# A change to a kernel

A Trainium2 kernel in raw Bass. Each change is traced through the code before it is run; then its result is given, and at the end why.

## The inputs

From the reference program:

~~~python
D_MODEL = 1024
BATCH = 1
SEQ = 128
DEPTH = 2
DEC_BATCH = 1
DEC_SEQ = 256
PAST_LEN = 128
GRID_W = 64
HEAD_DIM = 64
N_Q_HEADS = 8
N_KV_HEADS = 2
GROUP = N_Q_HEADS // N_KV_HEADS
ATT_W = N_Q_HEADS * HEAD_DIM
KV_W = N_KV_HEADS * HEAD_DIM
N_FREQ = HEAD_DIM // 4
ROPE_THETA = 10000.0
CONV_W = 512
POOL_W = 512
POOL_SIZES = (2, 4, 8, 16)
POOL_GROUPS = 4
POOL_GC = POOL_W // POOL_GROUPS
N_BRANCH = 4
BRANCH_W = 512
D_FF = -(-(8 * D_MODEL) // (3 * 256)) * 256
BLOCK = 128
WINDOW = 128
EPS = 1e-6
NEG = -1e30
kernel_name = "hybrid_diffusion_prefix_trunk_step"
_drawn_inputs = setup_inputs
def setup_inputs(seed: int = 0) -> dict:
    key = jax.random.key(seed)
    ks = jax.random.split(key, 32)
    n = lambda k, s, sc: jax.random.normal(k, s, jnp.float32) * sc
    n_in = 2 * ATT_W + 4 * KV_W + 3 * CONV_W + POOL_W + N_BRANCH * D_MODEL
    cshape = (DEC_BATCH, DEPTH, PAST_LEN, N_KV_HEADS, HEAD_DIM)
    return {
        'x_prompt': n(ks[0], (BATCH, SEQ, D_MODEL), 1.0),
        'x_sample': n(ks[1], (DEC_BATCH, DEC_SEQ, D_MODEL), 1.0),
        'cache_k_attn': n(ks[2], cshape, 1.0),
        'cache_v_attn': n(ks[3], cshape, 1.0),
        'cache_k_win': n(ks[4], cshape, 1.0),
        'cache_v_win': n(ks[5], cshape, 1.0),
        'c': n(ks[6], (DEC_BATCH, D_MODEL), 1.0),
        'c_ctx': n(ks[7], (D_MODEL,), 1.0),
        'w_mod': n(ks[8], (DEPTH, D_MODEL, 6 * D_MODEL), 0.5 * D_MODEL ** -0.5),
        'b_mod': n(ks[9], (DEPTH, 6 * D_MODEL), 0.01),
        'g_mix': 1.0 + n(ks[10], (DEPTH, D_MODEL), 0.02),
        'g_ffn': 1.0 + n(ks[11], (DEPTH, D_MODEL), 0.02),
        'w_in': n(ks[12], (DEPTH, D_MODEL, n_in), D_MODEL ** -0.5),
        'gq_attn': 1.0 + n(ks[13], (DEPTH, HEAD_DIM), 0.02),
        'gk_attn': 1.0 + n(ks[14], (DEPTH, HEAD_DIM), 0.02),
        'gq_win': 1.0 + n(ks[15], (DEPTH, HEAD_DIM), 0.02),
        'gk_win': 1.0 + n(ks[16], (DEPTH, HEAD_DIM), 0.02),
        'sink_win': n(ks[17], (DEPTH, N_Q_HEADS), 0.5),
        'conv_w': n(ks[18], (DEPTH, 3, CONV_W), 3 ** -0.5),
        'pool_w': n(ks[19], (DEPTH, POOL_GROUPS, POOL_GC, POOL_GC), POOL_GC ** -0.5),
        'pool_scale': 1.0 + n(ks[20], (DEPTH, POOL_W), 0.1),
        'w_branch': n(ks[21], (DEPTH, N_BRANCH, BRANCH_W, D_MODEL), BRANCH_W ** -0.5),
        'w_out': n(ks[22], (DEPTH, D_MODEL, D_MODEL), D_MODEL ** -0.5),
        'w_gate_up': n(ks[23], (DEPTH, D_MODEL, 2 * D_FF), D_MODEL ** -0.5),
        'w_down': n(ks[24], (DEPTH, D_FF, D_MODEL), D_FF ** -0.5),
    }
def setup_inputs(seed=0):
    import zlib
    import numpy as np
    out = dict(_drawn_inputs(seed))
    spreads = {}
    factors = {'cache_k_attn': 6.536,
     'cache_v_attn': 5.238,
     'cache_k_win': 5.266,
     'cache_v_win': 4.307,
     'b_mod': 3.164,
     'g_mix': 2.835,
     'g_ffn': 7.342,
     'gq_attn': 8.0,
     'gk_attn': 2.848,
     'gq_win': 8.0,
     'gk_win': 2.725,
     'sink_win': 8.0,
     'pool_scale': 2.87}
    for name, (base, spread) in spreads.items():
        noise = np.random.default_rng([zlib.crc32(name.encode()), seed]).standard_normal(out[name].shape)
        drawn = base * np.exp(spread * noise) if base else spread * noise
        out[name] = __import__('jax').numpy.asarray(drawn.astype(out[name].dtype))
    for name, factor in factors.items():
        out[name] = (out[name] * factor).astype(out[name].dtype)
    return out
~~~

## The kernel

This version passes the check below. Parts that the changes do not touch are left out, as marked.

~~~python
from contextlib import ExitStack
import numpy as np
import concourse.bass as bass
import concourse.mybir as mybir
P = 128
F32 = mybir.dt.float32
F32R = mybir.dt.float32r
ALU = mybir.AluOpType
ACT = mybir.ActivationFunctionType
AXX = mybir.AxisListType.X
DEPTH = 2
D = 1024
DC = D // P
T_LAT, T_CTX = 256, 128
T = T_LAT + T_CTX
TT = T // P
# ... lines 17 to 37 left out
RING = 4
# ... lines 39 to 45 left out
K_ID, K_PERM, K_HEAD, K_MEAN = 0, 128, 256, 258
# ... lines 47 to 76 left out
AHEAD = ("load", "mod", "sel", "cond_next", "load_next", "dot_next", "load_tail_next")
# ... lines 78 to 83 left out
def plan():
# ... lines 85 to 99 left out
        for half in range(2):
# ... lines 101 to 117 left out
    base = {}
    for n, u in enumerate(units):
        base.setdefault(u["kind"], n)
    U = len(units)
    hooks = [[] for _ in range(U)]
# ... lines 123 to 130 left out
    for i, at in reversed(list(enumerate((6, 7, 7, 7, 8, 9, 10, 11, 12, 13)))):
# ... lines 132 to 154 left out
    n_attn = range(P0, base["gate"] + 32)
    weight = sum(units[n]["K"] for n in n_attn)
    done = k = 0
    mid = [[] for _ in range(U)]
    for n in n_attn:
        for where in (mid, hooks):
# ... lines 161 to 166 left out
    for x, at in enumerate((2, 4, 6, 8, 10, 12)):
        hooks[AC + at - 2].insert(0, ("load", x))
        hooks[AC + at].append(("mod", x))
        hooks[AC + at + 1].insert(0, ("sel", x))
    hooks[base["out"]] += [("load_late", x) for x in range(4)]
    F = base["a"]
    hooks[F + 3].append(("cond_next", 0))
    for x in range(2):
        hooks[F + 3].append(("load_next", x))
    for x in range(4):
        hooks[F + 5 + 2 * x].append(("dot_next", x))
        hooks[F + 5 + 2 * x].append(("load_next", x + 2))
    for x in range(16, 20):
        hooks[F + 5 + 2 * x].append(("dot_next", x))
        hooks[F + 5 + 2 * x].append(("load_next", x + 2))
    for x in range(20, DOTS):
        at = base["down"] + 1 + 2 * (x - 20)
        hooks[at].append(("dot_next", x))
# ... lines 185 to 190 stand in the diff
    return units, slab_of, hooks, mid, base, last_unit
UNITS, SLABS, HOOKS, MID, BASE, LAST_UNIT = plan()
U, S = len(UNITS), len(SLABS)
N_Q, N_P, N_G = 0, BASE["u"], BASE["gate"]
N_AC, N_O = N_G + 32, BASE["out"]
N_F, N_D = BASE["a"], BASE["down"]
assert U % RING == 0 and S % RING == 0
class Signal:
    def __init__(self, sem, per_layer, before=0, step=1):
        self.sem, self.per_layer, self.before, self.step = sem, per_layer, before, step
    def __call__(self, l, k):
        return self.sem, (l * self.per_layer + (k + self.before + 1)) * self.step
class Steps:
    def __init__(self, sem, sizes, name):
        self.sem, self.sizes, self.name = sem, sizes, name
# ... lines 206 to 210 left out
    def enter(self, what, i):
        self.marks.append((what, self.n, self.offset))
        self.offset = self.offset + i * self.sizes.get((self.name, what), 1)
    def leave(self, times):
        what, n, offset = self.marks.pop()
# ... lines 216 to 218 left out
def program(nc, io, sizes):
    with ExitStack() as ctx:
        base = (nc.sbuf_base + 63) // 64 * 64
        top = base
        def place(name, shape, dt=F32, at=None):
            nonlocal top
            size = (2 if dt == mybir.dt.bfloat16 else 4) * int(np.prod(shape[1:]))
            size = (size + 31) // 32 * 32
            if at is None:
                at, top = top, top + size
            place.end = at + size
            return nc.alloc_sbuf_tensor_at(name, shape, dt, offset=at)
        raw = place("raw", [P, RING, SLAB])
        w_hi = place("w_hi", [P, RING, DC * P], F32R)
        w_lo = place("w_lo", [P, RING, DC * P], F32R)
# ... lines 234 to 239 stand in the diff
        f_hi = place("f_hi", [P, FC, T], F32R)
        f_lo = place("f_lo", [P, FC, T], F32R)
        br_hi = place("br_hi", [P, 16, T], F32R, at=G)
        br_lo = place("br_lo", [P, 16, T], F32R, at=G + 16 * T * 4)
# ... lines 244 to 248 left out
        assert place.end <= top
# ... lines 250 to 265 left out
        assert place.end <= top, (place.end, top)
        nx = place("nx", [P, 4, T], at=Z)
        nf = place("nf", [P, 4, T], at=place.end)
        tok = place("tok", [P, TT, D], at=G)
# ... lines 270 to 325 left out
        ident = const[:, K_ID:K_ID + P]
        def psum(name, shape):
            return ctx.enter_context(nc.psum_tensor(name, shape, F32))
        bank = psum("bank", [P, RING, 512])
        sc = psum("sc", [P, 2, 512])
        tr = psum("tr", [P, 2, 512])
        def signal(name, per_layer, before=0, step=1):
            return Signal(ctx.enter_context(nc.semaphore(name)), per_layer, before, step)
# ... lines 334 to 361 left out
        turned = signal("turned", 0)
# ... lines 363 to 418 left out
        merge_begun = signal("merge_begun", 8)
        merge_product = signal("merge_product", 24)
        merged_split = signal("merged_split", 8)
        x_ready = signal("x_ready", 16, before=8)
# ... lines 423 to 429 stand in the diff
        q_rs_ready = signal("q_rs_ready", 10)
        x_summed = signal("x_summed", 14, before=7)
        pads_zeroed = signal("pads_zeroed", 2)
        merge_done = signal("merge_done", 24)
# ... lines 434 to 443 left out
        y_stored = signal("y_stored", 0, step=16)
        block = ctx.enter_context(nc.Block())
        def load_vector(engine, k):
            rows = [
                (V_BMOD, 48, io["b_mod"]), (V_GMIX, 8, io["g_mix"]), (V_GFFN, 8, io["g_ffn"]),
                (V_CONV, 12, io["conv_w"]), (V_PSC, 4, io["pool_scale"]),
            ]
            if k < 5:
                r, n, src = rows[k]
                src = src.rearrange("l a (k p) -> (a k) l p", p=P) if k == 3 else src.rearrange("l (k p) -> k l p", p=P)
                engine.dma_start(vec_raw[r:r + n, :, :], src).then_inc(vectors_in.sem, 16)
            elif k < 9:
                g = k - 5
                src = io[("gq_attn", "gk_attn", "gq_win", "gk_win")[g]].unsqueeze(1).unsqueeze(0)
                engine.dma_start(vec_raw[V_GAIN + g:V_GAIN + g + 1, :, :].rearrange("a l (r c) -> a l r c", r=2),
                                 src.broadcast_to([1, DEPTH, 2, HD])).then_inc(vectors_in.sem, 16)
            else:
                src = io["sink_win"].rearrange("l h -> (l h)").unsqueeze(0)
                engine.dma_start(sink[:, :, :].rearrange("p l h -> p (l h)"), src.broadcast_to([P, DEPTH * NQ]))\
                    .then_inc(vectors_in.sem, 16)
        tail_bank = [sc[:, 0, :], sc[:, 1, :], tr[:, 1, :]]
        tail_slab = [tail_h0[:, :], tail_h1[:, :], tail_w[:, :]]
        tail_row = [next_row[:, 0, :], next_row[:, 1, :], mod_row[:, 0, :]]
        start_bank = [bank[:, 3, :], tr[:, 1, :], sc[:, 0, :], sc[:, 1, :]]
# ... lines 468 to 475 left out
        def attended(to, i):
            m, cs, t = attention_step(i)
            return to[:, 8 + 4 * m + cs[0]:9 + 4 * m + cs[-1], P * t:P * t + P]
        def attn_bank(i):
            n = len(attention_step(i)[1])
            return tr[:, 0, 512 - P * n:512].rearrange("p (c q) -> p c q", c=n)
        def sums_of(w):
            return (ps_a, ps_b)[(w.bit_length() - 2) % 2]
        def mod_index(i, it):
            return i + it * 6
        late_bank = [sc[:, 0, :], sc[:, 1, :], tr[:, 1, :], bank[:, (N_F + 3) % RING, :]]
# ... lines 487 to 498 stand in the diff
                        hook(l, what, i, it)
        def load_chunk(engine, to, l, chunk, done):
            engine.dma_start(to, io["w_mod_t"][l, chunk].rearrange("a p k -> p (a k)")).then_inc(done, 16)
        def load_mod(engine, w, l, columns, done):
            src = io["w_mod"][l].rearrange("(k p) c -> p k c", p=P)
            to = w.rearrange("p (k c) -> p k c", k=DC)
            for k in (slice(4, 8), slice(0, 4)):
                engine.dma_start(to[:, k, :], src[:, k, columns]).then_inc(done, 16)
        def weights_of(n, to):
            u = UNITS[n]
            K, j, slot = u["K"], u["part"], u["slab"] % RING
            if u["shape"] == "pair":
                dst = to[:, n % RING, :].rearrange("p (k g c) -> p k g c", k=DC, g=2)
                return dst, raw[:, slot, :].rearrange("p (k g i c) -> p k g i c", k=DC, g=2, i=2)[:, :, :, j, :]
            dst = to[:, n % RING, 0:K * P].rearrange("p (k c) -> p k c", k=K)
            return dst, raw[:, slot, 0:K * 2 * P].rearrange("p (k c) -> p k c", k=K)[:, :, P * j:P * j + P]
        @block.sync
        def _(sp):
            def slab(l, s, it=0, per=0):
                slot = s % RING
                layer = l % DEPTH if s < 2 and not isinstance(l, int) else l
                before, wrap = (s - RING) % S, U if s < RING else 0
                sp.wait_ge(*lo_ready(l, LAST_UNIT[before] - wrap + it * (2 * per)))
                dst, done = raw[:, slot, :], slab_in[slot].sem
                def load(to, rows):
                    sp.dma_start(to, rows).then_inc(done, 16)
                def rows_of(w, c0, stride=0, K=DC, k0=0):
                    c = bass.ds(c0 + it * stride, 256) if per else slice(c0, c0 + 256)
                    to = dst[:, 0:K * 256].rearrange("p (k c) -> p k c", k=K)
                    rows = w.rearrange("(k p) c -> p k c", p=P)
# ... lines 529 to 533 left out
                elif what[0] == "pair":
                    w = io["w_in"][layer].rearrange("(k p) c -> p k c", p=P)
                    to = dst.rearrange("p (k g c) -> p k g c", k=DC, g=2)
# ... lines 537 to 540 left out
                elif what[0] == "heads":
                    to = dst[:, 0:4 * 256].rearrange("p (k c) -> p k c", k=4)
# ... lines 543 to 549 left out
                else:
                    _, s4, k0, K = what
                    rows_of(io["w_down"][l], 256 * s4, K=K, k0=k0)
            sp.dma_start(const[:, 0:NK_FIRST], io["const"][:, 0:NK_FIRST]).then_inc(loaded.sem, 16)
            sp.dma_start(c_raw[0:DC, :], io["c"].rearrange("a (k p) -> (a k) p", p=P)).then_inc(loaded.sem, 16)
            sp.dma_start(c_raw[DC:2 * DC, :], io["c_ctx"].rearrange("(k p) -> k p", p=P)).then_inc(loaded.sem, 16)
            for k in range(10):
                load_vector(sp, k)
            for k in range(8):
# ... lines 559 to 561 left out
                if k >= 6:
                    sp.wait_ge(*start_sum(0, k - 6))
                g = start_group(k)
                load_mod(sp, start_slot(k), 0, slice(256 * g, 256 * g + 256), start_in[k % 6].sem)
            sp.dma_start(const[:, NK_FIRST:], io["const"][:, NK_FIRST:]).then_inc(loaded_all.sem, 16)
            sp.wait_ge(*cond_row_ready(0, 0))
            sp.dma_start(cond_row.rearrange("c (k p) -> (c k) p", p=P), cond_sg[:, 1, :]).then_inc(cond_stored.sem, 16)
# ... lines 569 to 572 left out
            with sp.Fori(0, DEPTH) as l:
                for s in range(2, a0):
                    if s == stores:
                        for m, name in enumerate(("attn", "win")):
                            sp.wait_ge(*k_out_ready(l, m))
                            sp.dma_start(io["k_" + name][0, l].rearrange("t h c -> t (h c)"), k_out[:, m, :])\
                                .then_inc(kv_stored.sem, 16)
                            sp.wait_ge(*v_ready(l, m))
                            sp.dma_start(io["v_" + name][0, l].rearrange("t h c -> t (h c)"), vals[:, m, TT, :])\
                                .then_inc(kv_stored.sem, 16)
                    slab(l, s)
                with sp.Fori(0, 2) as it:
# ... lines 585 to 588 left out
                with sp.Fori(0, 5) as it:
                    for s in range(f1, f1 + 4):
                        slab(l, s, it, 4)
                for s in range(d0, S):
                    slab(l, s)
# ... lines 594 to 606 stand in the diff
                K = UNITS[n]["K"]
                a = slice(k * P, k * P + P)
                return w_hi[:, n % RING, a], w_lo[:, n % RING, a]
            def product(out, w, r, start, stop):
                pe.matmul(out, w[1], r[0], start=start, stop=False)
                pe.matmul(out, w[0], r[1], start=False, stop=False)
                return pe.matmul(out, w[0], r[0], start=False, stop=stop)
            def right_operand(n, k, it):
# ... lines 615 to 624 left out
                if kind == "down":
                    return f_hi[:, u["k0"] + k, :], f_lo[:, u["k0"] + k, :]
                return h_hi[:, k, :], h_lo[:, k, :]
            def out_bank(n):
                u = UNITS[n]
                b = (u["i"] % 4) if u["kind"] == "down" else n % RING
                return bank[:, b, 0:T]
            def unit(l, n, it=0, per=0):
                u = UNITS[n]
                pe.wait_ge(*lo_ready(l, n + it * per))
                first, last = u.get("first", True), u.get("last", True)
# ... lines 636 to 642 left out
            def three_units(l, n, chunk_ready, chunks=range(DC)):
                if chunks[0] == 0:
                    for m in range(n, n + 3):
                        pe.wait_ge(*lo_ready(l, m))
                for k in chunks:
# ... lines 648 to 652 left out
            def statistics(l, which):
                pe.wait_ge(*x_summed(l, 7 * which - 1))
                pe.wait_ge(*x_squared(l, 8 * which - 1))
                for t in range(TT):
                    part = slice(P * t, P * t + P)
                    pe.matmul(tr[:, 0, t:t + 1], x_acc[:, part], const[:, K_MEAN:K_MEAN + 1], start=True, stop=False)
                    ins = pe.matmul(tr[:, 0, t:t + 1], x_sq[:, 1, part], const[:, K_MEAN:K_MEAN + 1], start=False, stop=True)
                ins.then_inc(x_stat.sem, 1)
            def broadcast(l, which):
                pe.wait_ge(*x_rs_ready(l, which))
                for t in range(TT):
                    ins = pe.transpose(tr[:, 0, P * t:P * t + P], x_rs[:, t:t + 1].broadcast_to([P, P]), ident)
# ... lines 665 to 667 left out
                for k in range(DC):
                    j = k % 4
                    ins = pe.matmul(out[32 * j:32 * j + 32, 0:2 * P], cond[:, k, :], w[:, k, :], start=k < 4, stop=k >= 4)
                ins.then_inc(done, 1)
            def mod_turn(out, row, done):
# ... lines 673 to 678 stand in the diff
                    pe.wait_ge(*reader[b])
            def hook(l, what, i, it):
                if what == "mod":
                    f, slot = mod_index(i, it), i % 2
                    pe.wait_ge(*mod_in[slot](0, i // 2 + it * 3))
                    if i >= 2:
                        pe.wait_ge(*mod_ready(0, f - 2))
                    mod_matmul(sc[:, slot, :], mod_w[:, slot, :], mod_sum.sem)
                elif what == "sel":
                    pe.wait_ge(*mod_row_ready(0, mod_index(i, it)))
                    mod_turn(sc[:, i % 2, :], mod_row[:, i % 2, :], mod_col.sem)
                elif what == "stat":
                    pe.wait_ge(*q_copied(l, i))
                    claim(1)
                    for t in range(TT):
                        ins = pe.matmul(tr[:, 1, T_LAT + 2 * t:T_LAT + 2 * t + 2], q_sq[:, i % 2, P * t:P * t + P],
# ... lines 695 to 697 left out
                elif what == "rnorm":
                    pe.wait_ge(*q_rs_ready(l, i))
                    claim(0)
                    for t in range(TT):
                        for g in range(2):
                            c = 2 * t + g
                            ins = pe.matmul(tr[64 * g:64 * g + 64, 0, P * t:P * t + P],
                                            q_rs[:, i, c:c + 1].broadcast_to([P, 64]), ident, start=True, stop=True)
# ... lines 706 to 714 left out
                elif what == "kout":
                    pe.wait_ge(*k_ready(l, i))
                    claim(0)
                    pe.transpose(tr[:, 0, 0:P], q_mix[:, i, CTX], ident).then_inc(k_turned.sem, 1)
                    reader[0] = k_out_ready(l, i)
                elif what == "cache":
                    pe.wait_ge(*past_in(l, 0))
                    claim(0)
                    pe.transpose(tr[:, 0, 0:P], k_past[:, i, :], ident).then_inc(past_turned.sem, 1)
                    reader[0] = past_split(l, i)
                elif what == "scores":
# ... lines 726 to 730 left out
                    ks = slice(0, PAST + T_LAT) if t < 2 else slice(PAST + T_LAT, PAST + T)
                    nk = ks.stop - ks.start
                    for n, c in enumerate(cs):
                        for r, (q_, k_) in enumerate(((q_lo, k_hi[:, m, :]), (q_hi, k_lo[m]), (q_hi, k_hi[:, m, :]))):
                            for g in range(2):
                                a = slice(64 * g, 64 * g + 64)
                                ins = pe.matmul(sc[:, g, nk * n:nk * n + nk], q_[a, 4 * m + c, P * t:P * t + P], k_[a, ks],
                                                start=r == 0, stop=r == 2)
                    ins.then_inc(scores.sem, 1)
                elif what == "probsT":
# ... lines 741 to 743 left out
                    for g in range(2):
                        for b in range(3 if attention_step(i)[2] < 2 else 2):
                            ins = pe.transpose(tr[:, g, P * b:P * b + P], prob[:, i % 2, g, P * b:P * b + P], ident)
                    ins.then_inc(probs_turned.sem, 1)
                    reader[0] = reader[1] = probs_t_ready(l, i)
                elif what == "attn":
# ... lines 750 to 755 left out
                    tiles = (0, 1, 2) if t < 2 else (3,)
                    for n in range(len(cs)):
                        to = slice(512 - P * (len(cs) - n), 512 - P * (len(cs) - n) + P)
                        for b, v in enumerate(tiles):
                            for g in range(2):
# ... lines 761 to 766 stand in the diff
                    n = BASE["pv"] + 8 * (i // 2) + i % 2 + 1
                    pe.wait_ge(*lo_ready(l, n + 4))
                    for to, at in ((LAT, 16), (CTX, 32 + T_LAT)):
                        ins = pe.matmul(bank[:, n % RING, to], pw[:, i, :], pin[:, i % 2, at:at + to.stop - to.start],
# ... lines 771 to 777 stand in the diff
            for k in range(DC):
                if k >= RING:
                    pe.wait_ge(*x_ready(0, k - RING - 8))
                for t in range(TT):
                    ins = pe.transpose(bank[:, k % RING, P * t:P * t + P], tok[:, t, P * k:P * k + P], ident)
                ins.then_inc(turned.sem, 1)
            pe.transpose(tr[:, 1, 0:2 * DC], c_raw[:, :], const[0:2 * DC, K_ID:K_ID + 2 * DC]).then_inc(turned.sem, 1)
            pe.wait_ge(*vectors_in(0, 9))
            for l in range(DEPTH):
                if l:
                    pe.wait_ge(*evicted(0, 2 * l - 1))
                pe.transpose(tr[:, 0, P * l:P * l + NV], vec_raw[:, l, :], const[0:NV, K_ID:K_ID + NV])\
                    .then_inc(turned.sem, 1)
                pe.wait_ge(*evicted(0, 2 * l))
                pe.matmul(tr[:, 0, 256 + 4 * l:256 + 4 * l + 4], const[:, K_PERM:K_PERM + P],
                          vec_all[:, l, V_GAIN:V_GAIN + 4], start=True, stop=True).then_inc(turned.sem, 1)
            pe.wait_ge(*evicted(0, 2 * DEPTH - 1))
# ... lines 795 to 811 left out
            with pe.Fori(0, DEPTH) as l:
# ... lines 813 to 825 left out
                with pe.Fori(0, 2) as it:
                    for n in range(N_AC, N_AC + 16):
# ... lines 828 to 830 left out
                        after(l, n, it)
# ... lines 832 to 834 left out
                def late(x):
                    pe.wait_ge(*late_in[x](l, 0))
                    if x == 3:
                        pe.wait_ge(*x_ready(l, 7))
# ... lines 839 to 850 left out
                with pe.Fori(0, 4) as it:
                    for n in range(N_F + 4, N_F + 12):
                        unit(l, n, it, 8)
                        after(l, n, it)
                for n in range(N_F + 36, N_D):
                    unit(l, n)
                    after(l, n)
                for n in range(N_D, U):
# ... lines 859 to 864 stand in the diff
                        mod_matmul(tail_bank[x], tail_slab[x], tail_sum.sem)
                    tail(0)
                    tail(1)
                    statistics(l + 1, 0)
                    tail(2)
                    broadcast(l + 1, 0)
                    for j in range(3):
# ... lines 872 to 885 stand in the diff
                u = UNITS[n]
                s = u["slab"]
                act.wait_ge(*slab_in[s % RING](l, s // RING + it * (per // 2 // RING)))
                act.wait_ge(*unit_done(l, n - RING + it * per))
                to, src = weights_of(n, w_hi)
                act.copy(to, src).then_inc(hi_ready.sem, 1)
            def post(l, n, it=0, per=0):
                u = UNITS[n]
                kind, i = u["kind"], u["i"]
                ps = bank[:, n % RING, 0:T]
                if kind in ("out", "proj", "b", "gc"):
                    if kind == "b":
                        k = i + it * 4
                        act.wait_ge(*ff_prod(l, k))
                        c = bass.ds(k, 1) if per else slice(i, i + 1)
# ... lines 901 to 904 left out
                if kind == "down":
                    if u["last"]:
# ... lines 907 to 909 left out
                if kind == "norm":
# ... lines 911 to 915 left out
                    act.copy(q_raw[:, i % 3, :], ps).then_inc(q_copied.sem, 1)
                elif kind == "v":
                    act.copy(v_t[:, i, :], ps).then_inc(v_copied.sem, 1)
                elif kind == "u":
                    act.copy(cu[:, i % 2, :], ps).then_inc(conv_in.sem, 1)
                elif kind == "gb":
                    act.copy(cgb[:, i % 2, :], ps).then_inc(conv_in.sem, 1)
                elif kind == "pv":
# ... lines 924 to 928 left out
                    act.copy(pin[:, i % 2, 32 + T_LAT:32 + T], ps[:, CTX]).then_inc(pool_in.sem, 1)
# ... lines 930 to 939 left out
            def square(l, k):
                act.wait_ge(*x_ready(l, k))
# ... lines 942 to 946 left out
            def hook(l, what, i, it):
                if what == "load":
# ... lines 949 to 954 left out
                elif what == "load_late":
                    act.wait_ge(*unit_done(l, N_O - 1))
                    load_mod(act, late_w[i], l, slice(256 * (20 + i), 256 * (21 + i)), late_in[i].sem)
                elif what == "mod":
# ... lines 959 to 962 left out
                    act.copy(mod_row[:, i % 2, :], sc[:, i % 2, 0:2 * P]).then_inc(mod_row_ready.sem, 1)
                elif what == "cond_next":
                    act.wait_ge(*late_ready(l, 3))
                    act.dma_start(cond_all[:, :, :].rearrange("p c k -> p (c k)"),
                                  cond_row.rearrange("c k -> (c k)").unsqueeze(0).broadcast_to([P, 2 * D])).then_inc(cond_in.sem, 16)
                elif what == "load_next":
                    j = i + it * 4
                    if i >= 2:
                        act.wait_ge(*dot_both(0, j - 2))
                    load_chunk(act, mod_t[:, i % 2, :], (l + 1) % DEPTH, bass.ds(j, 1) if i < 6 else slice(i, i + 1),
                               dot_in[i % 2].sem)
                elif what == "load_tail_next":
# ... lines 975 to 980 stand in the diff
                elif what == "cache":
                    act.wait_ge(*past_turned(l, i))
                    act.copy(k_hi[:, i, 0:PAST], tr[:, 0, 0:P]).then_inc(past_hi.sem, 1)
                elif what == "split":
                    act.wait_ge(*(k_ready(l, i) if i < 2 else q_mixed(l, i)))
                    to, src = qk_of(i)
                    act.copy(to[0], src).then_inc(qk_hi.sem, 1)
                elif what == "scores":
# ... lines 989 to 993 left out
                    for n, c in enumerate(cs):
                        for g in range(2):
                            k, r = len(cs) * g + n, 2 * t + g
                            ins = act.activation(prob[:, i % 2, g, nk * n:nk * n + nk], sc[:, g, nk * n:nk * n + nk], ACT.Exp,
# ... lines 998 to 1002 left out
                elif what == "probsT":
# ... lines 1004 to 1009 left out
                    act.copy(prob_t[:, i % 2, :, 0:nb, :], tr[:, :, 0:P * nb].rearrange("p g (b q) -> p g b q", b=nb))\
                        .then_inc(probs_t_ready.sem, 1)
                elif what == "attn":
                    act.wait_ge(*attn_out(l, i))
                    act.copy(attended(br_hi, i), attn_bank(i)).then_inc(attn_hi.sem, 1)
                elif what == "conv":
                    act.wait_ge(*conv_ready(l, i))
                    act.copy(br_hi[:, i, LAT], cy[:, i % 2, 0:T_LAT])
                    act.copy(br_hi[:, i, CTX], cy[:, i % 2, T_LAT + 1:T + 1]).then_inc(conv_hi.sem, 1)
                elif what == "poolsplit":
                    act.wait_ge(*pooled(l, i))
                    n = BASE["pv"] + 8 * (i // 2) + i % 2
                    act.activation(br_hi[:, 4 + i, :], bank[:, (n + 1) % RING, 0:T], ACT.Identity,
                                   scale=vec[:, V_PSC + i:V_PSC + i + 1]).then_inc(pool_hi.sem, 1)
            def norm(l, which, start=None):
                shift = (M_SH1, M_SH2)[which]
                for d in range(DC):
# ... lines 1027 to 1033 left out
                    for c, part in enumerate((LAT, CTX)):
                        ins = act.activation(h_hi[:, d, part], nx[:, d % 4, part], ACT.Identity,
                                             scale=gain[:, which, d, c:c + 1], bias=modc[:, shift + d, c:c + 1])
                    ins.then_inc(h_hi_ready.sem, 1)
            def slot(l, n, it=0, per=0):
                if n + LOOKAHEAD >= U:
                    with act.If(l < DEPTH - 1):
# ... lines 1041 to 1047 stand in the diff
                act.dma_start(tok[:, t, :], rows).then_inc(tok_in.sem, 16)
            for k in range(DC):
                if k == 4:
                    act.wait_ge(*turned(0, DC))
                    act.activation(cond_t[:, 0, :], tr[:, 1, 0:2 * DC], ACT.Tanh, scale=0.5).then_inc(cond_tanh.sem, 1)
                    act.copy(cond_t[:, 1, :], tr[:, 1, 0:2 * DC]).then_inc(cond_tanh.sem, 1)
                    act.activation(cond_sg[:, 0, :], c_raw[:, :], ACT.Tanh, scale=0.5).then_inc(cond_tanh.sem, 1)
                act.wait_ge(*x_ready(0, k - 8))
# ... lines 1056 to 1058 left out
            def start(j):
                for k in (2 * j, 2 * j + 1):
# ... lines 1061 to 1063 left out
                    act.copy(next_row[:, k % 2, :], start_bank[k % 4][:, 0:2 * P]).then_inc(start_row_ready.sem, 1)
# ... lines 1065 to 1069 left out
            with act.Fori(0, DEPTH) as l:
# ... lines 1071 to 1080 left out
                for j in range(4):
                    act.wait_ge(*late_sum(l, j))
                    act.copy(late_row[j], late_bank[j][:, 0:2 * P]).then_inc(late_row_ready.sem, 1)
# ... lines 1084 to 1088 left out
                        slot(l, n, it, 8)
                for n in range(N_F + 36, U):
                    slot(l, n)
                with act.If(l < DEPTH - 1):
                    for j in range(3):
# ... lines 1094 to 1102 stand in the diff
            def split(l, n, it=0, per=0):
                dve.wait_ge(*hi_ready(l, n + it * per))
                to, src = weights_of(n, w_lo)
                hi, _ = weights_of(n, w_hi)
                dve.tensor_tensor(to, src, hi.bitcast(F32), ALU.subtract).then_inc(lo_ready.sem, 1)
            def lo_part(to, x_, hi, scale=None):
                if scale is None:
                    return dve.tensor_tensor(to, x_, hi.bitcast(F32), ALU.subtract)
                return dve.scalar_tensor_tensor(to, x_, scale, hi.bitcast(F32), ALU.mult, ALU.subtract)
            def residual(l, n, k):
                u = UNITS[n]
                b = (u["i"] % 4) if u["kind"] == "down" else n % RING
                g = (M_G1 if k < 8 else M_G2) + k % 8
                for c, part in enumerate((LAT, CTX)):
                    xs = x[:, k % 8, part]
                    ins = dve.scalar_tensor_tensor(xs, bank[:, b, part], modc[:, g, c:c + 1], xs, ALU.mult, ALU.add)
                ins.then_inc(x_ready.sem, 1)
            def before_split(l, n, it, per):
                u = UNITS[n]
                kind, i = u["kind"], u["i"]
                ps = bank[:, n % RING, 0:T]
# ... lines 1124 to 1126 left out
                elif kind == "down" and u["last"]:
# ... lines 1128 to 1179 left out
            def mod_columns(c, src, t, b, summed, done):
                tiles = src[:, 0:2 * P].rearrange("p (y j c) -> p y c j", y=2, j=4)[:, :, 0:2, :]
                dve.reduce_sum(mod_sums[:, t, :, :], tiles, AXX).then_inc(summed[0], 1)
# ... lines 1183 to 1185 left out
            def hook(l, what, i, it):
# ... lines 1187 to 1191 left out
                elif what == "dot_next":
# ... lines 1193 to 1199 left out
                    for c, (sem, value) in enumerate((dot_first(0, j), dot_both(0, j))):
# ... lines 1201 to 1210 left out
                elif what == "stat":
# ... lines 1212 to 1222 left out
                    _, mix = qk_of(i)
# ... lines 1224 to 1234 left out
                elif what == "rnorm":
                    _, mix = qk_of(i)
                    dve.wait_ge(*q_bcast(l, i))
                    dve.wait_ge(*q_mixed(l, i))
                    dve.tensor_tensor(mix, mix, tr[:, 0, 0:T], ALU.mult).then_inc(k_ready.sem, 1)
                elif what == "cache":
                    dve.wait_ge(*past_hi(l, i))
                    lo_part(k_lo[i][:, 0:PAST], tr[:, 0, 0:P], k_hi[:, i, 0:PAST]).then_inc(past_split.sem, 1)
                elif what == "split":
                    dve.wait_ge(*qk_hi(l, i))
                    to, src = qk_of(i)
                    lo_part(to[1], src, to[0]).then_inc(qk_split.sem, 1)
# ... lines 1247 to 1312 left out
            def mean_square(l, which):
                dve.wait_ge(*x_stat(l, which))
                dve.tensor_scalar(x_ms, tr[:, 0, 0:TT], EPS, None, ALU.add).then_inc(x_ms_ready.sem, 1)
            def norm(l, which, start=None):
# ... lines 1317 to 1324 left out
                def normed(d):
                    if d >= 4:
                        dve.wait_ge(*h_hi_ready(l, 8 * which + d - 4))
                    dve.tensor_tensor(nx[:, d % 4, :], x[:, d, :], tr[:, 0, 0:T], ALU.mult).then_inc(x_normed.sem, 1)
# ... lines 1329 to 1374 left out
            for k in range(DC):
                dve.wait_ge(*turned(0, k))
                dve.tensor_copy(x[:, k, :], bank[:, k % RING, 0:T]).then_inc(x_ready.sem, 1)
# ... lines 1378 to 1387 left out
            for l in range(DEPTH):
                dve.wait_ge(*turned(0, 1 + DC + 2 * l))
                dve.tensor_copy(vec_all[:, l, 0:NV], tr[:, 0, P * l:P * l + NV]).then_inc(evicted.sem, 1)
                dve.wait_ge(*turned(0, 2 + DC + 2 * l))
                dve.tensor_copy(vec_all[:, l, NV:NVX], tr[:, 0, 256 + 4 * l:256 + 4 * l + 4]).then_inc(evicted.sem, 1)
            dve.wait_ge(*evicted(0, 2 * DEPTH - 1))
# ... lines 1394 to 1414 left out
            with dve.Fori(0, DEPTH) as l:
# ... lines 1416 to 1430 left out
                for j in range(4):
                    dve.wait_ge(*late_col(l, j))
                    mod_columns(slice(40 + 2 * j, 42 + 2 * j), late_bank[j], 2 + j, vec[:, 40 + 2 * j:42 + 2 * j],
# ... lines 1434 to 1443 left out
                with dve.If(l < DEPTH - 1):
                    mean_square(l + 1, 0)
                    vectors(l + 1, (l + 1) % DEPTH)
                    norm(l + 1, 0)
                    for j in range(3):
                        dve.wait_ge(*tail_col(0, j))
# ... lines 1450 to 1458 stand in the diff
            def add_square(l, k):
                if k % 8 in (0, 7):
                    return
                pool.wait_ge(*x_squared(l, k))
# ... lines 1463 to 1495 left out
            def rms(l, which):
                pool.wait_ge(*x_ms_ready(l, which))
                pool.tensor_tensor(x_rs, x_ms, exponent[:, 0:1].broadcast_to([P, TT]), ALU.pow).then_inc(x_rs_ready.sem, 1)
# ... lines 1499 to 1503 left out
            with pool.Fori(0, DEPTH) as l:
# ... lines 1505 to 1512 left out
                pool.dma_start(pw[:, :, :], io["pool_w"][l].rearrange("g c e -> c g e")).then_inc(pw_in.sem, 16)
# ... lines 1514 to 1535 left out
SHAPES_OUT = {
# ... lines 1537 to 1540 left out
def build(make, shapes, sizes):
    nc = make()
    io = {n: nc.dram_tensor(f"in_{n}", s, F32, kind="ExternalInput").ap() for n, s in shapes.items()}
    io |= {n: nc.dram_tensor(f"out_{n}", s, F32, kind="ExternalOutput").ap() for n, s in SHAPES_OUT.items()}
# ... lines 1545 to 1560 left out
~~~

## The check

Each version is built for the chip and then run in the instruction-level simulator with its race detector on. The run must end, and the outputs must be finite and agree with the reference within bounds. A version can fail by a data race, a semaphore race, a deadlock, NaN or inf, wrong values, a read of memory that it has not written, or a refusal by the build. The simulator fills memory that was never written with NaN and refuses most reads of bytes that still belong to an earlier tile. The race detector takes semaphore waits and drains, with what follows from them, as order. Queue order serves between TensorE's matmuls and transposes, except in the row-tile case below; on another engine it does not order a compute instruction's write after an earlier compute instruction's read, whatever the distance. It also counts as data races, when nothing orders them, two engines on one PSUM bank and 32-partition quadrant, reads included; two matmuls from different row tiles of one tiling mode into one bank and quadrant; and two Pool instructions in which different Q7 cores both read or both write the same 16 partitions, the cores being counted from each operand's start partition. A wait on an engine's compute instruction covers its earlier compute instructions. Most reads of SBUF or PSUM bytes last written under another tensor's name are refused, padding included.

## Change 1, to the kernel above

~~~diff
--- before.py
+++ after.py
@@ -185,6 +185,8 @@
         if x + 2 < DOTS:
             hooks[at].append(("load_next", x + 2))
     hooks[base["down"] + 4] += [("load_tail_next", x) for x in range(3)]
+    for piece, at in enumerate((18, 19, 20, 27, 28)):
+        hooks[base["down"] + at].append(("y", piece))
     last_unit = {}
     for n, u in enumerate(units):
         last_unit[u["slab"]] = n
@@ -234,6 +236,7 @@
         x = place("x", [P, DC, T])
         h_hi = place("h_hi", [P, DC, T], F32R)
         tail_h0 = place("tail_h0", [P, SLAB], at=place.end - DC * T * 4)
+        y_tok = place("y_tok", [P, TT, D], at=top - DC * T * 4)
         h_lo = place("h_lo", [P, DC, T], F32R)
         tail_h1 = place("tail_h1", [P, SLAB], at=place.end - DC * T * 4)
         G = top
@@ -423,7 +426,8 @@
         ff_prod = signal("ff_prod", FC)
         ff_split = signal("ff_split", FC)
         evicted = signal("evicted", 0)
-        result_out = [signal(f"result_out{s}", 0) for s in range(2)]
+        y_turned = signal("y_turned", 0)
+        y_out = signal("y_out", 0)
         cond_ready = signal("cond_ready", 0)
         dve_step = ctx.enter_context(nc.semaphore("dve_step"))
         x_rs_ready = signal("x_rs_ready", 2)
@@ -487,12 +491,34 @@
         late_w = [mod_w[:, 0, :], mod_w[:, 1, :], late_w0[:, :], late_w1[:, :]]
         late_row = [mod_row[:, 0, :], mod_row[:, 1, :], next_row[:, 0, :], next_row[:, 1, :]]
         cond_row = nc.dram_tensor("cond_row", (2, D), F32, kind="Internal").ap()
+        Y_PIECES = [(range(0, 4), range(0, 1)), (range(0, 4), range(1, 2)), (range(0, 4), range(2, 3)),
+                    (range(4, 6), range(0, 2)), (range(4, 6), range(2, 3)), (range(6, 7), range(0, 3)), (range(7, 8), range(0, 3))]
+        y_bank = [sc[:, 0, :], sc[:, 1, :], tr[:, 0, :], tr[:, 1, :], sc[:, 0, :], sc[:, 1, :], tr[:, 0, :]]
+        def y_piece(j):
+            chunks, tiles = Y_PIECES[j]
+            n = P * len(chunks)
+            return (y_tok[:, tiles[0]:tiles[-1] + 1, P * chunks[0]:P * chunks[0] + n],
+                    y_bank[j][:, 0:n * len(tiles)].rearrange("p (t c) -> p t c", c=n))
+        def store_piece(engine, j, prompt):
+            chunks, tiles = Y_PIECES[j]
+            c = slice(P * chunks[0], P * chunks[-1] + P)
+            if prompt:
+                engine.dma_start(io["y_prompt"][0, :, c], y_tok[:, 2, c]).then_inc(y_stored.sem, 16)
+            else:
+                last = min(tiles[-1], 1)
+                rows = io["y_sample"][0, P * tiles[0]:P * last + P, c].rearrange("(t p) c -> p t c", p=P)
+                engine.dma_start(rows, y_tok[:, tiles[0]:last + 1, c]).then_inc(y_stored.sem, 16)
         def run_hooks(engine, l, n, it, hook, takes, mid):
             hooks = mid + HOOKS[n]
             for what, i in hooks:
-                if what not in AHEAD:
+                if what not in AHEAD and what != "y":
                     hook(l, what, i, it)
-            following = [h for h in hooks if h[0] in takes]
+            stored = [h for h in hooks if h[0] == "y" and "y" in takes]
+            if stored:
+                with engine.If(l > DEPTH - 2):
+                    for what, i in stored:
+                        hook(l, what, i, it)
+            following = [h for h in hooks if h[0] in takes and h[0] != "y"]
             if following:
                 with engine.If(l < DEPTH - 1):
                     for what, i in following:
@@ -594,13 +620,14 @@
                 with sp.If(l < DEPTH - 1):
                     slab(l + 1, 0)
                     slab(l + 1, 1)
-            for k in range(2 * TT):
-                t, half = k // 2, slice(D // 2 * (k % 2), D // 2 * (k % 2) + D // 2)
-                sp.wait_ge(*result_out[k % 2](0, t))
-                to = io["y_sample"][0, P * t:P * t + P, half] if t < 2 else io["y_prompt"][0, :, half]
-                sp.dma_start(to, tok[:, t, half]).then_inc(y_stored.sem, 16)
+            for j in range(7):
+                sp.wait_ge(*y_out(0, j))
+                if j not in (2, 4):
+                    store_piece(sp, j, False)
+                if j in (2, 4):
+                    store_piece(sp, j, True)
             sp.wait_ge(*kv_stored(DEPTH - 1, 0))
-            sp.wait_ge(*y_stored(0, 2 * TT - 1))
+            sp.wait_ge(*y_stored(0, 8))
         @block.tensor
         def _(pe):
             def parts(n, k):
@@ -673,6 +700,16 @@
                 for y in range(2):
                     ins = pe.transpose(out[:, P * y:P * y + P], row[:, P * y:P * y + P], ident)
                 ins.then_inc(done, 1)
+            def y_turn(l, j):
+                chunks, tiles = Y_PIECES[j]
+                pe.wait_ge(*x_ready(l, 8 + chunks[-1]))
+                if j >= 4:
+                    pe.wait_ge(*y_out(0, j - 4))
+                _, out = y_piece(j)
+                for n, t in enumerate(tiles):
+                    for m, k in enumerate(chunks):
+                        ins = pe.transpose(out[:, n, P * m:P * m + P], x[:, k, P * t:P * t + P], ident)
+                ins.then_inc(y_turned.sem, 1)
             reader = {}
             def claim(b):
                 if reader.get(b):
@@ -761,6 +798,8 @@
                                 ins = pe.matmul(tr[64 * g:64 * g + 64, 0, to], vals[:, m, v, 64 * g:64 * g + 64],
                                                 prob_t[:, i % 2, g, b + n, :], start=b == 0, stop=v == tiles[-1])
                     ins.then_inc(attn_out.sem, 1)
+                elif what == "y":
+                    y_turn(l, i)
                 elif what == "pool":
                     pe.wait_ge(*pool_ready(l, i))
                     pe.wait_ge(*pw_in(l, 0))
@@ -771,7 +810,7 @@
                                         start=True, stop=True)
                     ins.then_inc(pooled.sem, 1)
             def after(l, n, it=0):
-                run_hooks(pe, l, n, it, hook, ("mod", "sel"), [])
+                run_hooks(pe, l, n, it, hook, ("mod", "sel", "y"), [])
             pe.nop().then_inc(unit_done.sem, RING)
             pe.wait_ge(*loaded(0, 2))
             pe.wait_ge(*tok_in(0, TT - 1))
@@ -859,6 +898,7 @@
                     if n < N_D + 8 and n % 2 == 0:
                         pe.wait_ge(*ff_split(l, UNITS[n]["k0"] + UNITS[n]["K"] - 1))
                     unit(l, n)
+                    after(l, n)
                 with pe.If(l < DEPTH - 1):
                     def tail(x):
                         pe.wait_ge(*tail_in[x](0, 0))
@@ -872,14 +912,8 @@
                         pe.wait_ge(*tail_row_ready(0, j))
                         mod_turn(tail_bank[j], tail_row[j], tail_col.sem)
                     three_units(l + 1, N_Q, lambda k: h_ready(l + 1, k))
-            pe.wait_ge(*x_ready(DEPTH - 1, 15))
-            for k in range(2 * TT):
-                if k >= RING:
-                    pe.wait_ge(*result_out[k % 2](0, (k - RING) // 2))
-                for c in range(4):
-                    ins = pe.transpose(bank[:, k % RING, P * c:P * c + P],
-                                       x[:, 4 * (k % 2) + c, P * (k // 2):P * (k // 2) + P], ident)
-                ins.then_inc(turned.sem, 1)
+            for j in (5, 6):
+                y_turn(DEPTH - 1, j)
         @block.scalar
         def _(act):
             def split(l, n, it=0, per=0):
@@ -975,6 +1009,9 @@
                     act.wait_ge(*(ff_split(l, FC - 1) if i == 2 else unit_done(l, N_D - 1)))
                     load_mod(act, tail_slab[i], (l + 1) % DEPTH, slice(256 * (DOTS // 2 + i), 256 * (DOTS // 2 + i + 1)),
                              tail_in[i].sem)
+                elif what == "y":
+                    act.wait_ge(*y_turned(0, i))
+                    act.copy(*y_piece(i)).then_inc(y_out.sem, 1)
                 elif what == "kout":
                     act.wait_ge(*k_turned(l, i))
                     act.copy(k_out[:, i, :], tr[:, 0, 0:P]).then_inc(k_out_ready.sem, 1)
@@ -1041,7 +1078,7 @@
                         split(l + 1, n + LOOKAHEAD - U)
                 else:
                     split(l, n + LOOKAHEAD, it, per)
-                run_hooks(act, l, n, it, hook, ("load", "mod", "cond_next", "load_next", "load_tail_next"), MID[n])
+                run_hooks(act, l, n, it, hook, ("load", "mod", "cond_next", "load_next", "load_tail_next", "y"), MID[n])
                 post(l, n, it, per)
             for t in range(TT):
                 rows = io["x_sample"][0, P * t:P * t + P, :] if t < 2 else io["x_prompt"][0]
@@ -1094,9 +1131,9 @@
                         act.wait_ge(*tail_sum(0, j))
                         act.copy(tail_row[j], tail_bank[j][:, 0:2 * P]).then_inc(tail_row_ready.sem, 1)
                     norm(l + 1, 0)
-            for k in range(1, 2 * TT, 2):
-                act.wait_ge(*turned(0, 1 + DC + 2 * DEPTH + k))
-                act.copy(tok[:, k // 2, D // 2:], bank[:, k % RING, :]).then_inc(result_out[1].sem, 1)
+            for j in (5, 6):
+                act.wait_ge(*y_out(0, j))
+                store_piece(act, j, True)
         @block.vector
         def _(dve):
             chain = Steps(dve_step, sizes, "dve")
@@ -1450,9 +1487,9 @@
                         c = slice(DOTS + 2 * j, DOTS + 2 * j + 2)
                         mod_columns(c, tail_bank[j], 1 + j, vec[:, c], tail_added(0, j), tail_ready.sem)
                 chain.leave(DEPTH)
-            for k in range(0, 2 * TT, 2):
-                dve.wait_ge(*turned(0, 1 + DC + 2 * DEPTH + k))
-                dve.tensor_copy(tok[:, k // 2, 0:D // 2], bank[:, k % RING, :]).then_inc(result_out[0].sem, 1)
+            for j in (5, 6):
+                dve.wait_ge(*y_turned(0, j))
+                dve.tensor_copy(*y_piece(j)).then_inc(y_out.sem, 1)
         @block.gpsimd
         def _(pool):
             chain = Steps(pool_step, sizes, "pool")
~~~

### Trace

1. Hunks in order.
 - plan(): hooks `("y", 0..4)` at down+18, 19, 20, 27, 28.
 - `y_tok` [P,3,1024] placed over `h_hi`.
 - `result_out` pair replaced by `y_turned` and `y_out`.
 - `Y_PIECES`, `y_bank`, `y_piece`, `store_piece`. `run_hooks` puts "y" under `If(l > DEPTH - 2)`.
 - SP stores by piece and expects nine completions.
 - PE: `y_turn`, hook "y", `after` added to the down loop, pieces 5 and 6 at the end.
 - ACT: copies of pieces 0 to 4, prompt stores of 5 and 6.
 - DVE: copies of pieces 5 and 6.

2. Space and aliasing. `y_tok` sits at `top - DC * T * 4`, after `h_hi` has moved `top`. `tail_h0` passes `at`, so `top` is unmoved. DC*T*4 = 8*384*4 = 12288 bytes; 3*1024*4 = 12288. It covers `h_hi` exactly, and `h_lo` still starts at `top`, so no bytes are added. The last `h_hi` readers in layer 1 are gate/up matmuls. ACT writes `y_tok` only after `act.wait_ge(*y_turned(0, i))`, posted by PE transposes issued after those matmuls; that wait covers them. `tail_h0` is loaded only under `l < DEPTH - 1`. Every `y_tok` byte stored is first written under that name. Closed.

3. Which unit finishes which chunk? `if n < N_D + 8 and n % 2 == 0` waits on `ff_split` up to `k0+K-1`; all 22 k-chunks must be covered in the first eight units, which suggests four k-pieces of two parts per 256 columns and 32 down units. Then chunks 0,1 end at units 6,7; 2,3 at 14,15; 4,5 at 22,23; 6,7 at 30,31. Piece 0 at 18 needs `x_ready(l, 11)`, from unit 15. Piece 3 at 27 needs `x_ready(l, 13)`, from unit 23. Pieces 5 and 6 need the residuals of 30 and 31, hence the code after the loop. The plan code itself is left out, but the hook positions agree.

4. Do the hooks deadlock? At slot 18 ACT waits for PE's transposes after unit 18. PE needs `lo_ready` of 18, split earlier, and the DVE residual of unit 15. Neither needs ACT beyond slot 18. The new `after` in the down loop brings PE only "y": `dot_next` and `load_tail_next` are in AHEAD and not in PE's takes. DVE gets no "y" because `what != "y"` and `"y" in takes` keep it out. No cycle appears.

5. Banks. Pieces use sc0, sc1, tr0, tr1, sc0, sc1, tr0. Widths: 512, 512, 512, 2*256, 256, 384, 384 columns, all at most one bank. Earlier users in layer 1 are the late modulation (sc0, sc1, tr1) and the second norm (tr0). DVE reads these before its down residuals, and PE waits `x_ready` from DVE, which covers the earlier DVE reads; ACT's reads of the late banks feed DVE's `late_col` through PE. Tail banks belong to layer 0. Fresh transposes replace old data. Operands are full 128 by 128 transposes, so row tiles do not differ. Reuse: j=4 waits `y_out` >= 1, j=5 >= 2, j=6 >= 3. ACT and DVE may read PSUM, and neither Pool nor DMA touches it.

6. Store counts. SP posts seven: sample for 0, 1, 3, 5, 6 and prompt for 2, 4. ACT posts prompt for 5 and 6. That is nine, and `y_stored(0, 8)` is 9*16 = 144. For j=5, `last = min(2, 1) = 1`, so tiles 0 and 1 go to the sample and tile 2 to the prompt. Columns: 0-511, 512-767, 768-895, 896-1023. Complete.

7. `y_out` has two producers: ACT for pieces 0 to 4 (`act.copy(*y_piece(i)).then_inc(y_out.sem, 1)`) and DVE for 5 and 6 (`dve.tensor_copy(*y_piece(j)).then_inc(y_out.sem, 1)`). Does every DVE increment follow ACT's fifth? DVE waits `y_turned(0, 5)`, value 6. PE reaches piece 5 after unit 31, `x_ready(l, 14)`, and `y_out(0, 1)`, value 2. None of these names ACT's copy of piece 4, whose increment is the fifth. PE for piece 6 waits only value 3.

8. Could weight splitting order it indirectly? Unit 31 needs ACT's `hi_ready` for 31, issued in slot 31 - LOOKAHEAD. In `slot`, `split(l, n + LOOKAHEAD, ...)` stands before `run_hooks`. With LOOKAHEAD 3, slot 28 issues the high part of unit 31 first and then waits for `y_turned(0, 4)` and copies piece 4. The copy then comes after the last ACT instruction PE and DVE depend on. With 2, slot 29 would follow the copy and order it. The constant is left out. `three_units` waits `lo_ready` of three units before its chunk loop, while ACT's `norm` runs before the next slots; with 2, the third split would wait behind the whole norm and the per-chunk waits would be pointless. Three or more is what the printed code indicates. Piece 3, copied in slot 27, precedes slot 28's split and is ordered with 3.

9. Consequence with 3: after four ACT increments, `y_out` can reach 5 from ACT's piece 4 or from DVE's piece 5. SP's `sp.wait_ge(*y_out(0, 4))` can be met by either, after which `store_piece(sp, 4, True)` reads `y_tok[:, 2, 512:768]`, perhaps before ACT has written it. Value 6 is equally ambiguous: four from ACT and two from DVE satisfy it. In usual timing ACT finishes long before unit 31's residual, so the values would probably come out right; order, however, must come from waits, and none exists. ACT's post for the last down units (left out) may wait on `x_ready`, but that delays ACT and does not hold DVE.

10. The other semaphore, `y_turned`, has PE alone as producer. `y_stored` is waited only at its full total. Both hold.

11. Weighing: placement, banks, store counts and progress hold. The fault found is the mixed `y_out` count at value 5, which different increments can meet; the data race on piece 4's bytes follows from it. The remaining doubt is the hidden LOOKAHEAD. The forecast is a semaphore race.

Verdict before the run: it fails with a semaphore race (chance of passing: 27 in 100).

### Result

The version failed with a semaphore race.

~~~text
SemaphoreRace: DVE (I-11257) increments semaphore 208:y_out from 5 to 6 and is not ordered after SP (I-1111)'s wait for it >= 5, which can be met by Activation (I-8202) (incremented it to 5) and also by this update: on hardware the wait may pass after either.
~~~

## Trying a fix

Steps 7 and 9 found it: 5 to 6 is DVE's increment for piece 5, unordered against Activation's fifth, for piece 4. A DVE wait for `y_out(0, 4)`, value 5, before its loop orders both DVE increments after all five; every printed threshold keeps its value.

~~~diff
--- before.py
+++ after.py
@@ -1488,4 +1488,5 @@
                         mod_columns(c, tail_bank[j], 1 + j, vec[:, c], tail_added(0, j), tail_ready.sem)
                 chain.leave(DEPTH)
+            dve.wait_ge(*y_out(0, 4))
             for j in (5, 6):
                 dve.wait_ge(*y_turned(0, j))
~~~

Until DVE passes value 5, only Activation can increment `y_out`, so values 1 to 5 name pieces 0 to 4, and 6 and 7 name DVE's copies. Activation's fifth copy needs the transposes of piece 4 and nothing DVE does after its layer loop, so no cycle arises. No count or byte changes. The remaining risk is a second fault in banks or aliasing that the first report hid. Chance of passing: 88 in 100.

The patched version passed the check.

The check found no second fault behind the first; the patch was not run on a chip. It cures the fault: both DVE increments now follow ACT's five. It gives up the freedom of DVE to copy piece 5 before ACT has copied piece 4. No other printed place needs mending: `y_turned` has PE alone as producer, and `y_stored` is awaited at its full total.

## Why change 1 failed

An increment that a wait did not count is safe if ordered after that wait, or after the increments it counted. Before the change each `result_out` semaphore had one producer.

On a chip DVE's increment could release SP early, and `store_piece(sp, 4, True)` would read `y_tok` columns before ACT wrote them. Actual harm needs ACT to lag behind DVE, likely rare; not run.

The trace in hindsight. Step 7 decided it. The result agrees with the reading in step 8 that the weight splits do not order DVE's update, but it does not show LOOKAHEAD itself; that constant is left out. Step 3's down-unit layout and step 5's account of earlier bank users also rest partly on left-out lines. Step 5's list leaves out the attention hooks, which also use `sc` and `tr` in layer 1, before the late modulation; its conclusion does not change. Recounted: 9 stores times 16 is 144, 8*384*4 and 3*1024*4 are both 12288, and the wait for j = 4 is 5. The data race that step 9 added on piece 4 was not reported.

To carry over. When a change lets two engines increment one counting semaphore by equal amounts, check for each waited value that every increment the wait does not count is ordered after that wait or after the increments it counts; otherwise the count does not say whose work is done. A wait for the full total, as on `y_stored`, leaves no increment uncounted.
